# A change to a kernel

A Trainium2 kernel in Tile for eight cores. Each change is traced through the code before it is run; then its result is given, and at the end why.

## The inputs

From the reference program:

~~~python
D_MODEL = 1024
BATCH = 1
SEQ = 1024
DEPTH = 1
HEAD_DIM = 64
N_HEADS_A = 8
N_HEADS_B = 4
N_HEADS_MEM = 4
W_A = N_HEADS_A * HEAD_DIM
W_B = N_HEADS_B * HEAD_DIM
W_M = N_HEADS_MEM * HEAD_DIM
MIX_WIDTH = W_A + W_B + W_M
DILATED_PATTERNS = ((128, 1), (512, 4), (2048, 16))
N_IDX_HEADS = 8
IDX_DIM = 64
TOPK_MAX = 256
N_MEM = 256
Q_BLOCK = 128
RMS_EPS = 1e-6
SPLIT_SIZES = (W_A, W_A, W_A, W_B, HEAD_DIM, HEAD_DIM, W_M, MIX_WIDTH,
               N_IDX_HEADS * IDX_DIM, IDX_DIM, N_IDX_HEADS)
IN_COLS = W_A * 3 + W_B + 2 * HEAD_DIM + W_M + MIX_WIDTH + N_IDX_HEADS * IDX_DIM + IDX_DIM + N_IDX_HEADS
kernel_name = "hybrid_dilated_dsa_memory_block"
_drawn_inputs = setup_float32
def setup_float32(seed: int = 0) -> dict:
    key = jax.random.key(0)
    ks = jax.random.split(key, 8)
    f32 = jnp.float32
    x = jax.random.normal(ks[0], (BATCH, SEQ, D_MODEL), f32)
    mem = jax.random.normal(ks[1], (BATCH, N_MEM, D_MODEL), f32)
    g_in = 1.0 + 0.01 * jax.random.normal(ks[2], (DEPTH, D_MODEL), f32)
    g_mem = 1.0 + 0.01 * jax.random.normal(ks[3], (DEPTH, D_MODEL), f32)
    w_in = jax.random.normal(ks[4], (DEPTH, D_MODEL, IN_COLS), f32) * (D_MODEL ** -0.5)
    w_mem_kv = jax.random.normal(ks[5], (DEPTH, D_MODEL, 2 * W_M), f32) * (D_MODEL ** -0.5)
    w_out = jax.random.normal(ks[6], (DEPTH, MIX_WIDTH, D_MODEL), f32) * (MIX_WIDTH ** -0.5)
    g_final = 1.0 + 0.01 * jax.random.normal(ks[7], (D_MODEL,), f32)
    return {"x": x, "mem": mem, "g_in": g_in, "g_mem": g_mem, "w_in": w_in,
            "w_mem_kv": w_mem_kv, "w_out": w_out, "g_final": g_final}
def setup_float32(seed=0):
    import zlib
    import numpy as np
    out = dict(_drawn_inputs(seed))
    spreads = {}
    factors = {'g_in': 4.214, 'g_mem': 8.0, 'g_final': 5.722}
    for name, (base, spread) in spreads.items():
        noise = np.random.default_rng([zlib.crc32(name.encode()), seed]).standard_normal(out[name].shape)
        drawn = base * np.exp(spread * noise) if base else spread * noise
        out[name] = __import__('jax').numpy.asarray(drawn.astype(out[name].dtype))
    for name, factor in factors.items():
        out[name] = (out[name] * factor).astype(out[name].dtype)
    return out
def setup_inputs():
    return {k: jnp.asarray(v).astype(jnp.bfloat16) for k, v in setup_float32(0).items()}
~~~

## The kernel

This version passes the check below.

~~~python
from contextlib import ExitStack
import numpy as np
import concourse.bass as bass
from concourse import mybir
from concourse.replica_groups import get_cc_xor_peer_info
BF = mybir.dt.bfloat16
FH = mybir.dt.float16
F32 = mybir.dt.float32
AF = mybir.ActivationFunctionType
OP = mybir.AluOpType
AX = mybir.AxisListType
GROUPS = [list(range(8))]
T = 1024
NIT = 6
NEG = -60000.0
def input_shard_spec():
    ax = ("core_a", "core_b", "hbm")
    return {"x": (None, ax, None), "mem": (None, ax, None)}
def _toeplitz():
    q = np.arange(128)[:, None]
    u = np.arange(1024)[None, :]
    d = q - u + 896
    m = ((d >= 0) & (d <= 128)).astype(int) + ((d >= 0) & (d <= 512) & (d % 4 == 0)) + ((d >= 0) & (d % 16 == 0))
    return np.where(m > 0, np.log(np.maximum(m, 1)), NEG).astype(np.float16)
def kernel(tc, ins, outs):
    nc = tc.nc
    x, mem, w, wkv, wo = ins["x"][0], ins["mem"][0], ins["w_in"][0], ins["w_mem_kv"][0], ins["w_out"][0]
    gin, gmem, gfin = ins["g_in"], ins["g_mem"], ins["g_final"]
    pid = nc.sync.partition_id()
    c_id = nc.inline_tensor(np.eye(128, dtype=np.float16), name="c_id")
    c_T = nc.inline_tensor(_toeplitz(), name="c_T")
    kr = np.stack([np.ones(T), np.arange(T)]).astype(np.float16)
    c_kr = nc.inline_tensor(kr, name="c_kr")
    qb = np.zeros((2, 4, 128), np.float16)
    for h in range(4):
        qb[1, h] = 2.0 ** (-2 * (h + 1))
    c_qb = nc.inline_tensor(qb, name="c_qb")
    qa = np.zeros((8, 2, T), np.float16)
    for h in range(8):
        qa[h, 1] = 2.0 ** (-(h + 1))
    c_qa = nc.inline_tensor(qa, name="c_qa")
    tk = (np.arange(8)[:, None] * 128 + np.arange(128)[None]).astype(np.float32)[:, :, None]
    c_tok = nc.inline_tensor(tk, name="c_tok")
    n = np.arange(T)[:, None] + 1.0
    cn = np.where(n > 256, 1.0 / np.sqrt(np.maximum(n - 256, 1.0)), 1e15) * 1.001
    w3 = (cn + 1.001 / 16) * 3.0 ** -(np.arange(NIT + 1) + 1.0)[None]
    tab = np.concatenate([w3[:, :NIT], w3[:, 1:] - w3[:, :NIT], 2 * w3[:, 1:] - w3[:, :NIT], w3[:, :1] - cn, 2 * w3[:, :1] - cn, cn,
                          np.tile(np.arange(8.0)[None], (T, 1))], 1)
    c_w3 = nc.inline_tensor(tab.astype(np.float32).reshape(8, 128, -1), name="c_w3")
    with (
        tc.sbuf_pool(name="sb", bufs=1) as sb,
        tc.sbuf_pool(name="wk", bufs=3) as wk,
        tc.psum_pool(name="pbig", bufs=2) as pbig,
        tc.psum_pool(name="psm", bufs=4) as psm,
        ExitStack() as es,
    ):
        def big(dt=F32):
            return pbig.tile([128, 1024], dt, name="big")
        def small(shape=(128, 512), dt=F32):
            return psm.tile(list(shape), dt, name="small")
        def mm(out, lhsT, rhs, start, stop):
            nc.tensor.matmul(out, lhsT=lhsT, rhs=rhs, start=start, stop=stop)
        def after(load, inst):
            tc.add_manual_dep(load.ins, inst.ins.name,
                              mybir.DependencyInfo(mybir.DependencyClass.Sync, mybir.DependencyReason.DATA),
                              reason="later load")
        ET = mybir.EngineType
        wr = w.rearrange("(k p) c -> p k c", p=128)
        xo = sb.tile([128, 1024], BF, name="xo")
        ident = sb.tile([128, 128], FH, name="ident")
        g16 = sb.tile([16, 128], BF, name="g16")
        wI = sb.tile([128, 8, 584], BF, name="wI")
        mo = sb.tile([32, 1024], BF, name="mo")
        tok = sb.tile([128, 1], F32, name="tok")
        w3t = sb.tile([128, 3 * NIT + 11], F32, name="w3t")
        wB = sb.tile([128, 8, 384], BF, name="wB")
        wA = sb.tile([128, 8, 4, 64], BF, name="wA")
        wM = sb.tile([128, 8, 256], BF, name="wM")
        wKV = sb.tile([128, 8, 512], BF, name="wKV")
        tmask = sb.tile([128, 1024], FH, name="tmask")
        wG = sb.tile([128, 8, 512], BF, name="wG")
        woT = sb.tile([128, 8, 1024], BF, name="woT")
        gf = sb.tile([128, 1024], BF, name="gf")
        gf32 = sb.tile([128, 1024], BF, name="gf32")
        kA = sb.tile([66, 1024], FH, name="kA")
        kB = sb.tile([66, 1024], FH, name="kB")
        qA = sb.tile([66, 1024], FH, name="qA")
        qB = sb.tile([66, 4, 128], FH, name="qB")
        recv1 = sb.tile([128, 8, 128], FH, name="recv1")
        hAll = sb.tile([128, 8, 8, 128], FH, name="hAll")
        recv3 = sb.tile([128, 8, 322], FH, name="recv3")
        rA = sb.tile([128, 8, 64], FH, name="rA")
        yall = [sb.tile([128, 8, 256], BF, name=f"yall{c}") for c in range(4)]
        nhalf = sb.tile([128, 1], F32, name="nhalf")
        nc.gpsimd.memset(nhalf[:], -0.5)
        half = sb.tile([128, 1], F32, name="half")
        nc.gpsimd.memset(half[:], 0.5)
        for c, t in enumerate(yall):
            (nc.vector if c < 3 else nc.gpsimd).memset(t[:, 1:8, :], 0.0)
        es.enter_context(tc.manual_schedule(engines={ET.PE, ET.Activation, ET.DVE, ET.Pool, ET.SP}))
        cc = es.enter_context(tc.collective(
            replica_groups=GROUPS, sems=8,
            shared_outs=[recv1[:], hAll[:], recv3[:], rA[:]] + [t[:] for t in yall]))
        sem = cc.sems
        ld = nc.sync.dma_start
        ld(out=xo[:], in_=x)
        ld(out=ident[:], in_=c_id[:])
        ld(out=g16[0:8, :], in_=gin[0].rearrange("(k p) -> k p", p=128))
        ld(out=g16[8:16, :], in_=gmem[0].rearrange("(k p) -> k p", p=128))
        ld(out=wI[:], in_=wr[:, :, 3200:3784])
        ld(out=tok[:], in_=c_tok[bass.ds(pid, 1), :, :].rearrange("a p b -> (a p) b"))
        ld(out=w3t[:], in_=c_w3[bass.ds(pid, 1), :, :].rearrange("a p b -> (a p) b"))
        ld(out=mo[:], in_=mem)
        ld(out=wB[:], in_=wr[:, :, 1536:1920])
        ld(out=kA[64:66, :], in_=c_kr[:])
        ld(out=kB[64:66, :], in_=c_kr[:])
        ld(out=qA[64:66, :], in_=c_qa[bass.ds(pid, 1), :, :].rearrange("a p b -> (a p) b"))
        ld(out=qB[64:66, :, :], in_=c_qb[:])
        gp = small()
        mm(gp[:, 0:16], g16[:], ident[0:16, 0:16], True, True)
        g32 = sb.tile([128, 2, 8], F32, name="g32")
        def norm_stats(src, n, name):
            junk = sb.tile([n, 1024], BF, name=name + "_j")
            ss = sb.tile([n, 2], F32, name=name + "_ss")
            nc.scalar.activation(junk[:, 0:512], src[:, 0:512], AF.Square, accum_out=ss[:, 0:1])
            nc.vector.tensor_tensor_reduce(out=junk[:, 512:1024], in0=src[:, 512:1024], in1=src[:, 512:1024], scale=1.0,
                                           scalar=1024 * 1e-6, op0=OP.mult, op1=OP.add, accum_out=ss[:, 1:2])
            return ss
        def norm_scale(ss, n, name):
            ms = sb.tile([n, 1], F32, name=name + "_ms")
            nc.vector.tensor_scalar(out=ms[:], in0=ss[:, 0:1], scalar1=ss[:, 1:2], scalar2=1.0 / 1024, op0=OP.add, op1=OP.mult)
            r = sb.tile([n, 1], F32, name=name + "_r")
            nc.gpsimd.tensor_tensor(out=r[:], in0=ms[:], in1=nhalf[0:n, :], op=OP.pow)
            return r
        def scale_rows(src, r, n, name):
            xn = sb.tile([n, 1024], FH, name=name + "_xn")
            for hs in (slice(0, 512), slice(512, 1024)):
                nc.vector.tensor_scalar(out=xn[:, hs], in0=src[:, hs], scalar1=r[:, 0:1], scalar2=None, op0=OP.mult)
            return xn
        def norm_T(src, xn, n, gsel, name):
            hT = sb.tile([128, 8, n], FH, name=name + "_hT")
            pts = [small((128, 4, n), FH), small((128, 2, n), FH), small((128, 2, n), FH)]
            for i, (pt, k0) in enumerate(zip(pts, (0, 4, 6))):
                m = 4 if i == 0 else 2
                for k in range(m):
                    nc.tensor.transpose(pt[:, k, :], xn[:, (k0 + k) * 128:(k0 + k + 1) * 128], ident[0:n, 0:n])
            for pt, k0, m in ((pts[0], 0, 4), (pts[2], 6, 2)):
                nc.vector.tensor_tensor(out=hT[:, k0:k0 + m, :], in0=pt[:],
                                        in1=g32[:, gsel, k0:k0 + m].unsqueeze(2).to_broadcast([128, m, n]), op=OP.mult)
            for k in range(2):
                nc.scalar.activation(hT[:, 4 + k, :], pts[1][:, k, :], AF.Copy, scale=g32[:, gsel, 4 + k:5 + k])
            return hT
        sx = norm_stats(xo, 128, "x")
        rx = norm_scale(sx, 128, "x")
        nc.vector.tensor_copy(g32[:].rearrange("p a b -> p (a b)"), gp[:, 0:16])
        io = sb.tile([128, 1024], F32, name="io")
        nc.gpsimd.iota(io[:], pattern=[[1, 1024]], base=0, channel_multiplier=0, allow_small_or_imprecise_dtypes=True)
        vA = sb.tile([128, 8, 65], FH, name="vA")
        nc.gpsimd.memset(vA[:, :, 64:65], 2.0)
        vM = sb.tile([128, 4, 2, 65], FH, name="vM")
        nc.gpsimd.memset(vM[:, :, :, 64:65], 2.0)
        send3 = sb.tile([128, 322], FH, name="send3")
        nc.gpsimd.memset(send3[64:128, 0:128], 0.0)
        nc.gpsimd.memset(send3[:, 192:194], 2.0)
        hT = norm_T(xo, scale_rows(xo, rx, 128, "x"), 128, 0, "x")
        send1 = sb.tile([128, 128], FH, name="send1")
        ps = small()
        for k in range(8):
            for a in range(2):
                mm(ps[a * 64:a * 64 + 64, 0:128], wI[:, k, 512:576], hT[:, k, :], k == 0, k == 7)
        nc.scalar.copy(send1[:], ps[:, 0:128])
        inc = cc.remote_dma_broadcast_einops(recv1[:], send1[:], remote_sem=sem[0], repeat="R p f -> S p R f")
        cc.wait_inc(sem[0], inc, acquire=[recv1[:]])
        inc = cc.remote_dma_broadcast_einops(hAll[:], hT[:], remote_sem=sem[1], repeat="R p k f -> S p R k f")
        cc.wait_inc(sem[1], inc, acquire=[hAll[:]])
        ps = small()
        for k in range(8):
            mm(ps[:, 0:8], hT[:, k, :], wI[:, k, 576:584], k == 0, k == 7)
        wIs = sb.tile([128, 8], F32, name="wIs")
        nc.vector.tensor_copy(wIs[:], ps[:, 0:8])
        diag = sb.tile([128, 8, 128], FH, name="diag")
        for h in range(8):
            nc.vector.tensor_scalar(out=diag[:, h, :], in0=ident[:], scalar1=wIs[:, h:h + 1], scalar2=None, op0=OP.mult)
        caus = sb.tile([128, 1024], F32, name="caus")
        nc.vector.tensor_scalar(out=caus[:], in0=io[:], scalar1=tok[:, 0:1], scalar2=-1e30, op0=OP.is_gt, op1=OP.mult)
        smm = norm_stats(mo, 32, "m")
        qI = sb.tile([128, 4, 128], FH, name="qI")
        for t in range(4):
            ps = small()
            for k in range(8):
                mm(ps[:, 0:128], wI[:, k, t * 128:(t + 1) * 128], hT[:, k, :], k == 0, k == 7)
            evq = nc.scalar.activation(qI[:, t, :], ps[:, 0:128], AF.Copy, scale=0.125)
        first = ld(out=wKV[:], in_=wkv.rearrange("(k p) c -> p k c", p=128))
        after(first, evq)
        for i, off in enumerate((0, 512, 1024, 2176)):
            ld(out=wA[:, :, i, :], in_=wr[:, :, bass.ds(pid * 64 + off, 64)])
        ld(out=wG[:], in_=wr[:, :, 2688:3200])
        ld(out=wM[:], in_=wr[:, :, 1920:2176])
        ld(out=tmask[:], in_=c_T[:])
        score = [small(), small()]
        rls = {}
        def relu(eng, out, src):
            if eng == "A":
                nc.scalar.activation(out, src, AF.Relu)
            else:
                nc.vector.tensor_scalar(out=out, in0=src, scalar1=0.0, scalar2=None, op0=OP.max)
        def lgt(t):
            pr, c = t // 2, t % 2
            rl = wk.tile([128, 1024], FH, name="rl")
            if t % 3 < 2:
                lg = big()
                pieces = [lg[:, 0:512], lg[:, 512:1024]]
            else:
                pieces = [small()[:], small()[:]]
            for a in range(2):
                mm(pieces[a], qI[a * 64:a * 64 + 64, pr, :], recv1[a * 64:a * 64 + 64, c * 4:(c + 1) * 4, :], True, True)
            if t % 3 < 2:
                relu("AD"[t % 3], rl[:], lg[:])
            else:
                for a in range(2):
                    relu("AD"[a], rl[:, a * 512:(a + 1) * 512], pieces[a])
            rls[t] = rl
        def acc(t):
            pr, c = t // 2, t % 2
            for a in range(2):
                h = pr * 2 + a
                mm(score[c][:], diag[:, h, :], rls[t][:, a * 512:(a + 1) * 512], h == 0, h == 7)
        for t in range(10):
            if t < 8:
                lgt(t)
            if t >= 2:
                acc(t - 2)
            if t == 5:
                rm = norm_scale(smm, 32, "m")
        ssq = sb.tile([128, 2], F32, name="ssq")
        ssb = sb.tile([128, 1024], F32, name="ssb")
        jd = sb.tile([128, 1024], BF, name="jd")
        ja = sb.tile([128, 1024], BF, name="ja")
        for c in range(2):
            cs, ds = slice(c * 512, (c + 1) * 512), slice(512 - c * 512, 1024 - c * 512)
            nc.vector.tensor_tensor(out=ssb[:, cs], in0=score[c][:], in1=caus[:, cs], op=OP.add)
            nc.scalar.activation(ja[:, ds], score[1 - c][:], AF.Square, accum_out=ssq[:, c:c + 1])
        sq = sb.tile([128, 1], F32, name="sq")
        nc.vector.tensor_tensor(out=sq[:], in0=ssq[:, 0:1], in1=ssq[:, 1:2], op=OP.add)
        rt = sb.tile([128, 1], F32, name="rt")
        nc.gpsimd.tensor_tensor(out=rt[:], in0=sq[:], in1=half[:], op=OP.pow)
        wt = sb.tile([128, 3 * NIT + 3], F32, name="wt")
        nc.vector.tensor_scalar(out=wt[:], in0=w3t[:, 0:3 * NIT + 3], scalar1=rt[:, 0:1], scalar2=None, op0=OP.mult)
        sect = {"p1": wt[:, 3 * NIT:3 * NIT + 1], "p2": wt[:, 3 * NIT + 1:3 * NIT + 2]}
        sh = wt[:, 3 * NIT + 2:3 * NIT + 3]
        ssp = sb.tile([128, 1024], F32, name="ssp")
        def count(i):
            c2 = wk.tile([128, 1], F32, name="c2")
            nc.scalar.activation(ja[:], ssb[:], AF.Sign, bias=sect["p2"], scale=-1.0, accum_out=c2[:])
            c1 = wk.tile([128, 1], F32, name="c1")
            nc.vector.tensor_scalar(out=jd[:], in0=ssb[:], scalar1=sect["p1"], scalar2=None, op0=OP.is_ge, op1=OP.add, accum_out=c1[:])
            sect["c"] = c1, c2
        def narrow(i):
            (c1, c2), p1, wi = sect["c"], sect["p1"], wt[:, i:i + 1]
            q1 = wk.tile([128, 1], F32, name="q1")
            q2 = wk.tile([128, 1], F32, name="q2")
            if i < NIT - 1:
                nc.vector.tensor_tensor(out=q2[:], in0=p1, in1=wt[:, 2 * NIT + i:2 * NIT + i + 1], op=OP.add)
                nc.vector.tensor_tensor(out=q1[:], in0=p1, in1=wt[:, NIT + i:NIT + i + 1], op=OP.add)
            else:
                nc.vector.tensor_tensor(out=q2[:], in0=p1, in1=sh, op=OP.add)
                nc.vector.tensor_scalar(out=q1[:], in0=p1, scalar1=wi, scalar2=sh, op0=OP.subtract, op1=OP.add)
            a1 = wk.tile([128, 1], F32, name="a1")
            nc.vector.tensor_scalar(out=a1[:], in0=c1[:], scalar1=255.5, scalar2=wi, op0=OP.is_ge, op1=OP.mult)
            a2 = wk.tile([128, 1], F32, name="a2")
            nc.vector.tensor_scalar(out=a2[:], in0=c2[:], scalar1=512.5, scalar2=wi, op0=OP.is_le, op1=OP.mult)
            n1 = wk.tile([128, 1], F32, name="n1")
            n2 = wk.tile([128, 1], F32, name="n2")
            nc.vector.scalar_tensor_tensor(out=n2[:], in0=a1[:], scalar=a2[:, 0:1], in1=q2[:], op0=OP.add, op1=OP.add)
            nc.vector.scalar_tensor_tensor(out=n1[:], in0=a1[:], scalar=a2[:, 0:1], in1=q1[:], op0=OP.add, op1=OP.add)
            sect["p1"], sect["p2"] = n1[:, 0:1], n2[:, 0:1]
        mn = scale_rows(mo, rm, 32, "m")
        count(0)
        ps = small()
        for k in range(8):
            mm(ps[0:64, 0:128], wB[:, k, 256:320], hT[:, k, :], k == 0, k == 7)
        for k in range(8):
            mm(ps[:, 128:192], hT[:, k, :], wB[:, k, 320:384], k == 0, k == 7)
        nc.scalar.copy(send3[0:64, 0:128], ps[0:64, 0:128])
        nc.scalar.copy(send3[:, 128:192], ps[:, 128:192])
        ps = small()
        for t in range(2):
            for k in range(8):
                mm(ps[:, t * 128:(t + 1) * 128], wB[:, k, t * 128:(t + 1) * 128], hT[:, k, :], k == 0, k == 7)
        dv = qB[0:64, :, :].rearrange("p (t a) f -> p t a f", a=2)
        for a in range(2):
            nc.scalar.activation(dv[:, :, a, :], ps[a * 64:a * 64 + 64, 0:256].rearrange("p (t f) -> p t f", t=2), AF.Copy, scale=0.125)
        mT = norm_T(mo, mn, 32, 1, "m")
        ps = small()
        for j in range(4):
            for k in range(8):
                mm(ps[:, j * 32:(j + 1) * 32], wKV[:, k, j * 128:(j + 1) * 128], mT[:, k, :], k == 0, k == 7)
        ev3 = nc.scalar.copy(send3[:, 194:322], ps[:, 0:128])
        after(ld(out=woT[:], in_=wo.rearrange("(k p) c -> p k c", p=128)), ev3)
        ld(out=gf[:], in_=gfin[:].unsqueeze(0).to_broadcast([128, 1024]))
        inc = cc.remote_dma_broadcast_einops(recv3[:], send3[:], remote_sem=sem[2], repeat="R p f -> S p R f")
        cc.wait_inc(sem[2], inc, acquire=[recv3[:]])
        nc.gpsimd.tensor_scalar(out=ssp[:], in0=ssb[:], scalar1=sh, scalar2=None, op0=OP.add)
        gA = sb.tile([128, 8, 64], FH, name="gA")
        gs = sb.tile([128, 512], FH, name="gs")
        qM = sb.tile([128, 2, 128], FH, name="qM")
        vMT = sb.tile([128, 2, 256], FH, name="vMT")
        nc.gpsimd.tensor_copy(kB[0:64, :].rearrange("p (r f) -> p r f", r=8), recv3[0:64, :, 0:128])
        nc.gpsimd.tensor_copy(vMT[:].rearrange("p t (r f) -> p t r f", r=8), recv3[:, :, 258:322].rearrange("p r (t f) -> p t r f", t=2))
        wqk = wA[:].rearrange("p k a c -> p k (a c)")
        def f_qk(c):
            ps = small()
            for k in range(8):
                mm(ps[:], wqk[:, k, 0:128], hAll[:, c * 4:(c + 1) * 4, k, :], k == 0, k == 7)
            nc.scalar.activation(qA[0:64, c * 512:(c + 1) * 512], ps[0:64, :], AF.Copy, scale=0.125)
            nc.scalar.copy(kA[0:64, c * 512:(c + 1) * 512], ps[64:128, :])
        def silu2(dst, t, g):
            nc.gpsimd.tensor_tensor(out=t[:], in0=t[:], in1=g[:], op=OP.mult)
            nc.gpsimd.tensor_tensor(out=dst, in0=t[:], in1=g[:], op=OP.add)
        def f_v(c):
            ps = small((128, 4, 128))
            for b in range(4):
                for k in range(8):
                    mm(ps[:, b, :], hAll[:, c * 4 + b, k, :], wqk[:, k, 128:256], k == 0, k == 7)
            t1 = wk.tile([128, 4, 64], FH, name="th2")
            t2 = wk.tile([128, 4, 64], FH, name="th3")
            nc.scalar.copy(vA[:, c * 4:(c + 1) * 4, 0:64], ps[:, :, 0:64])
            nc.scalar.activation(t1[:], ps[:, :, 64:128], AF.Tanh, scale=0.5)
            nc.scalar.copy(t2[:], ps[:, :, 64:128])
            silu2(gA[:, c * 4:(c + 1) * 4, :], t1, t2)
        def f_gate():
            ps = small()
            for k in range(8):
                mm(ps[:], hT[:, k, :], wG[:, k, :], k == 0, k == 7)
            t1 = sb.tile([128, 512], FH, name="th1")
            t2 = sb.tile([128, 512], FH, name="th4")
            nc.scalar.activation(t1[:], ps[:], AF.Tanh, scale=0.5)
            nc.scalar.copy(t2[:], ps[:])
            silu2(gs[:], t1, t2)
        def f_m():
            ps = small()
            for t in range(2):
                for k in range(8):
                    mm(ps[:, t * 128:(t + 1) * 128], wM[:, k, t * 128:(t + 1) * 128], hT[:, k, :], k == 0, k == 7)
            nc.scalar.activation(qM[:].rearrange("p t f -> p (t f)"), ps[:, 0:256], AF.Copy, scale=0.125)
            pt = small((128, 4, 128), FH)
            for t in range(2):
                for b in range(2):
                    nc.tensor.transpose(pt[:, t * 2 + b, :], vMT[:, t, b * 128:(b + 1) * 128], ident[:])
            for b in range(2):
                nc.scalar.copy(vM[:, :, b, 0:64].rearrange("p (t a) f -> p t a f", a=2),
                               pt[:, :, :].rearrange("p (t b) (a f) -> p t b a f", b=2, a=2)[:, :, b])
        oBM = sb.tile([128, 512], FH, name="oBM")
        oA = sb.tile([128, 8, 64], FH, name="oA")
        seq = [("A", i) for i in range(8)] + [("M", 0)] + [("B", i) for i in range(4)]
        st = {}
        ON_DVE = (4, 6, 8, 10)
        def u_S(j):
            kind, i = seq[j]
            S = big()
            P = wk.tile([128, 1024], FH, name="P")
            if kind == "M":
                for h in range(4):
                    hp = slice((h % 2) * 64, (h % 2) * 64 + 64)
                    co = 194 + (h // 2) * 32
                    mm(S[:, (h // 2) * 256 + (h % 2) * 512:(h // 2) * 256 + (h % 2) * 512 + 256], qM[hp, h // 2, :], recv3[hp, :, co:co + 32], True, True)
                nm = wk.tile([128, 4], F32, name="nm4")
                nc.vector.tensor_reduce(out=nm[:], in_=S[:].rearrange("p (h m) -> p h m", h=4), axis=AX.X, op=OP.max, negate=True)
                for s in range(4):
                    nc.scalar.activation(P[:, s * 256:(s + 1) * 256], S[:, s * 256:(s + 1) * 256], AF.Exp, bias=nm[:, s:s + 1], scale=1.0)
                nb = 8
            else:
                if kind == "A":
                    q, kk, nb, mask = qA[:, i * 128:(i + 1) * 128], kA, i + 1, tmask[:, 1024 - (i + 1) * 128:1024]
                else:
                    q, kk, nb, mask = qB[:, i, :], kB, 8, sel[:]
                n = nb * 128
                for c0 in range(0, n, 512):
                    c1 = min(n, c0 + 512)
                    mm(S[:, c0:c1], q, kk[:, c0:c1], True, True)
                nm = wk.tile([128, 1], F32, name="nm")
                sm = wk.tile([128, 1024], F32, name="sm")
                nc.vector.tensor_tensor_reduce(out=sm[:, 0:n], in0=S[:, 0:n], in1=mask, scale=-1.0, scalar=3e38,
                                               op0=OP.add, op1=OP.min, accum_out=nm[:])
                for c0 in range(0, n, 512 if j == len(seq) - 1 else 1024):
                    c1 = min(n, c0 + (512 if j == len(seq) - 1 else 1024))
                    nc.scalar.activation(P[:, c0:c1], sm[:, c0:c1], AF.Exp, bias=nm[:, 0:1], scale=-1.0)
            st[j] = (P, nb)
        def u_T(j):
            P, nb = st[j]
            if j >= len(seq) - 2:
                pt = big(FH)[:].rearrange("p (b f) -> p b f", b=8)
            else:
                pt = small((128, 8, 128), FH)[:]
            for b in range(nb):
                nc.tensor.transpose(pt[:, b, :], P[:, b * 128:(b + 1) * 128], ident[:])
            PT = wk.tile([128, 8, 128], FH, name="PT")
            if j == len(seq) - 1:
                nc.vector.tensor_copy(PT[:, 0:4, :], pt[:, 0:4, :])
                nc.vector.tensor_copy(PT[:, 4:8, :], pt[:, 4:8, :])
            elif j in ON_DVE:
                nc.vector.tensor_copy(PT[:, 0:nb, :], pt[:, 0:nb, :])
            else:
                nc.scalar.copy(PT[:, 0:nb, :], pt[:, 0:nb, :])
            st[j] = (PT, nb)
        Os = {}
        def u_PV(j):
            kind, i = seq[j]
            PT, nb = st[j]
            grp = 2 if kind == "B" else 4 if kind == "A" else 1
            ng = 2 if kind == "B" else 4
            if i % grp == 0:
                O = small((128, ng, 65))
                Os[0] = O
            O = Os[0]
            if kind == "M":
                for s in range(4):
                    h = (s % 2) * 2 + s // 2
                    for b in range(2):
                        mm(O[:, h, :], PT[:, s * 2 + b, :], vM[:, h, b, :], b == 0, b == 1)
            else:
                for b in range(nb):
                    v = vA[:, b, :] if kind == "A" else recv3[:, b, 128:193]
                    mm(O[:, i % grp, :], PT[:, b, :], v, b == 0, b == nb - 1)
            if i % grp == grp - 1:
                if kind == "A":
                    gate, dst = gA[:, i - 3:i + 1, :], oA[:, i - 3:i + 1, :]
                else:
                    o = 256 if kind == "M" else (i - 1) * 64
                    gate = gs[:, o:o + ng * 64].rearrange("p (h f) -> p h f", h=ng)
                    dst = oBM[:, o:o + ng * 64].rearrange("p (h f) -> p h f", h=ng)
                pend.append((kind, ng, O, gate, dst))
        pend = []
        def flush():
            while pend:
                kind, ng, O, gate, dst = pend.pop()
                rl = wk.tile([128, ng, 1], F32, name="rl_")
                nc.vector.reciprocal(rl[:], O[:, :, 64:65])
                on = wk.tile([128, ng, 64], FH, name="on")
                nc.vector.tensor_tensor(out=on[:], in0=O[:, :, 0:64], in1=rl[:].to_broadcast([128, ng, 64]), op=OP.mult)
                (nc.vector if kind == "B" else nc.gpsimd).tensor_tensor(out=dst, in0=on[:], in1=gate, op=OP.mult)
        def step(j):
            if j < len(seq):
                u_S(j)
            if j >= 2:
                u_T(j - 2)
            flush()
            if j >= 3:
                u_PV(j - 3)
        narrow(0)
        count(1)
        f_qk(0)
        narrow(1)
        count(2)
        f_qk(1)
        narrow(2)
        count(3)
        f_v(0)
        narrow(3)
        count(4)
        f_v(1)
        step(0)
        narrow(4)
        count(5)
        step(1)
        f_gate()
        narrow(5)
        lo, hi = sect["p1"], sect["p2"]
        below = sb.tile([128, 1024], F32, name="below")
        nlt = sb.tile([128, 1], F32, name="nlt")
        nc.scalar.activation(ja[:], ssp[:], AF.Sign, bias=hi, scale=-1.0, accum_out=nlt[:])
        nc.vector.scalar_tensor_tensor(out=below[:], in0=ssp[:], scalar=hi, in1=ssp[:], op0=OP.is_lt, op1=OP.mult)
        step(2)
        top = sb.tile([128, 8], F32, name="top")
        nc.vector.max(out=top[:], in_=below[:])
        f_m()
        step(3)
        rk = sb.tile([128, 1], F32, name="rk")
        nc.vector.tensor_scalar(out=rk[:], in0=nlt[:], scalar1=0.5, scalar2=-257.0, op0=OP.mult, op1=OP.add)
        oh = sb.tile([128, 8], F32, name="oh")
        th = sb.tile([128, 1], F32, name="th")
        nc.vector.scalar_tensor_tensor(out=oh[:], in0=w3t[:, 3 * NIT + 3:3 * NIT + 11], scalar=rk[:, 0:1], in1=top[:], op0=OP.is_equal, op1=OP.mult, accum_out=th[:])
        step(4)
        nc.vector.tensor_tensor(out=th[:], in0=th[:], in1=lo, op=OP.max)
        sel = sb.tile([128, 1024], FH, name="sel")
        nc.vector.tensor_scalar(out=sel[:], in0=ssp[:], scalar1=th[:, 0:1], scalar2=NEG, op0=OP.is_lt, op1=OP.mult)
        for j in range(5, 12):
            step(j)
            if j == 10:
                flush()
                inc = cc.remote_dma_broadcast_einops(rA[:], oA[:], remote_sem=sem[3], rearrange="R p S f -> S p R f")
                cc.wait_inc(sem[3], inc, acquire=[rA[:]])
        nc.gpsimd.tensor_scalar(out=gf32[:], in0=gf[:], scalar1=32.0, scalar2=None, op0=OP.mult)
        step(12)
        oT = sb.tile([128, 8, 128], FH, name="oT")
        y = [small(), small()]
        def tr(dst, src, n):
            pt = big(FH)[:].rearrange("p (b f) -> p b f", b=8)
            for j in range(n):
                nc.tensor.transpose(pt[:, j, :], src[:, j * 128:(j + 1) * 128], ident[:])
            nc.scalar.copy(dst, pt[:, 0:n, :])
        def ym(j, c, stop=False):
            mm(y[c][:], oT[:, j, :], woT[:, j, c * 512:(c + 1) * 512], False, stop)
        for c in range(2):
            mm(y[c][:], ident[:], xo[:, c * 512:(c + 1) * 512], True, False)
        u_T(11)
        flush()
        u_PV(10)
        tr(oT[:, 6:8, :], oBM[:, 256:512], 2)
        for j in (6, 7):
            for c in range(2):
                ym(j, c)
        flush()
        u_T(12)
        tr(oT[:, 0:4, :], rA[:].rearrange("p r f -> p (r f)"), 4)
        u_PV(11)
        tr(oT[:, 4:5, :], oBM[:, 0:128], 1)
        u_PV(12)
        for j in (0, 1, 2, 3, 4):
            for c in range(2):
                ym(j, c)
        flush()
        tr(oT[:, 5:6, :], oBM[:, 128:256], 1)
        ssy = sb.tile([128, 2], F32, name="ssy")
        jy = sb.tile([128, 1024], BF, name="jy")
        for c in range(2):
            cs = slice(c * 512, (c + 1) * 512)
            ym(5, c, stop=True)
            nc.scalar.activation(jy[:, cs], y[c][:], AF.Square, accum_out=ssy[:, c:c + 1])
        msy = sb.tile([128, 1], F32, name="msy")
        nc.vector.tensor_scalar(out=msy[:], in0=ssy[:, 0:1], scalar1=ssy[:, 1:2], scalar2=1024 * 1e-6, op0=OP.add, op1=OP.add)
        ry = sb.tile([128, 1], F32, name="ry")
        nc.gpsimd.tensor_tensor(out=ry[:], in0=msy[:], in1=nhalf[:], op=OP.pow)
        yo = [sb.tile([128, 256], BF, name=f"yo{c}") for c in range(4)]
        for c in range(4):
            cs = slice(c * 256, (c + 1) * 256)
            nc.vector.scalar_tensor_tensor(out=yo[c][:], in0=y[c // 2][:, (c % 2) * 256:(c % 2) * 256 + 256], scalar=ry[:, 0:1], in1=gf32[:, cs], op0=OP.mult, op1=OP.mult)
        for arm in tc.SwitchCoreId([ET.Pool], n=128):
            rank = arm.logical % 8
            base = arm.logical - rank
            if rank:
                peer = get_cc_xor_peer_info(arm.logical, rank, node_id_4=arm.node_id_4)
                for c in range(4):
                    cc.remote_dma(yall[c][:, rank, :], yo[c][:], remote_sem=sem[4 + c], pid=peer.peer_pid,
                                  routing_id=peer.peer_routing_id, dma_engine_mask=peer.peer_dma_mask)
            else:
                cc.wait_entry_barrier(synchronizes=[t[:] for t in yall])
                tot = 0
                for r in range(1, 8):
                    tot += bin(get_cc_xor_peer_info(base + r, r, node_id_4=arm.node_id_4).peer_dma_mask).count("1")
                for c in range(4):
                    cc.wait_inc(sem[4 + c], tot, acquire=[yall[c][:]])
        ov = outs[0][0].rearrange("(r p) c -> p r c", p=128)
        for c in range(4):
            ld(out=ov[:, 0, c * 256:(c + 1) * 256], in_=yo[c][:])
        for c in range(4):
            ld(out=ov[:, 1:8, c * 256:(c + 1) * 256], in_=yall[c][:, 1:8, :])
~~~

## The check

Each version is built for the chip and then run in the instruction-level simulator with its race detector on. The run must end, and the outputs must be finite and agree with the reference within bounds. A version can fail by a data race, a semaphore race, a deadlock, NaN or inf, wrong values, a read of memory that it has not written, or a refusal by the build. The simulator fills memory that was never written with NaN and refuses most reads of bytes that still belong to an earlier tile. Tile gives a tile its slot at its first write; tiles of one tag take their slots in the order in which the code first writes them, while other ready work may be reordered; a deadlock over slots is found when the kernel is built.

## Change 1, to the kernel above

~~~diff
--- before.py
+++ after.py
@@ -81,11 +81,10 @@
         wG = sb.tile([128, 8, 512], BF, name="wG")
         woT = sb.tile([128, 8, 1024], BF, name="woT")
         gf = sb.tile([128, 1024], BF, name="gf")
-        gf32 = sb.tile([128, 1024], BF, name="gf32")
-        kA = sb.tile([66, 1024], FH, name="kA")
-        kB = sb.tile([66, 1024], FH, name="kB")
-        qA = sb.tile([66, 1024], FH, name="qA")
-        qB = sb.tile([66, 4, 128], FH, name="qB")
+        kA = sb.tile([128, 1024], FH, name="kA")
+        kB = sb.tile([128, 1024], FH, name="kB")
+        qA = sb.tile([128, 1024], FH, name="qA")
+        qB = sb.tile([128, 4, 128], FH, name="qB")
         recv1 = sb.tile([128, 8, 128], FH, name="recv1")
         hAll = sb.tile([128, 8, 8, 128], FH, name="hAll")
         recv3 = sb.tile([128, 8, 322], FH, name="recv3")
@@ -97,6 +96,8 @@
         nc.gpsimd.memset(half[:], 0.5)
         for c, t in enumerate(yall):
             (nc.vector if c < 3 else nc.gpsimd).memset(t[:, 1:8, :], 0.0)
+        for t in (kA[64:128, :], kB[64:128, :], qA[64:128, :], qB[64:128, :, :]):
+            nc.vector.memset(t, 0.0)
         es.enter_context(tc.manual_schedule(engines={ET.PE, ET.Activation, ET.DVE, ET.Pool, ET.SP}))
         cc = es.enter_context(tc.collective(
             replica_groups=GROUPS, sems=8,
@@ -274,7 +275,7 @@
             nc.vector.scalar_tensor_tensor(out=n2[:], in0=a1[:], scalar=a2[:, 0:1], in1=q2[:], op0=OP.add, op1=OP.add)
             nc.vector.scalar_tensor_tensor(out=n1[:], in0=a1[:], scalar=a2[:, 0:1], in1=q1[:], op0=OP.add, op1=OP.add)
             sect["p1"], sect["p2"] = n1[:, 0:1], n2[:, 0:1]
-        mn = scale_rows(mo, rm, 32, "m")
+        nc.gpsimd.tensor_scalar(out=ssp[:], in0=ssb[:], scalar1=sh, scalar2=None, op0=OP.add)
         count(0)
         ps = small()
         for k in range(8):
@@ -290,17 +291,19 @@
         dv = qB[0:64, :, :].rearrange("p (t a) f -> p t a f", a=2)
         for a in range(2):
             nc.scalar.activation(dv[:, :, a, :], ps[a * 64:a * 64 + 64, 0:256].rearrange("p (t f) -> p t f", t=2), AF.Copy, scale=0.125)
-        mT = norm_T(mo, mn, 32, 1, "m")
-        ps = small()
-        for j in range(4):
-            for k in range(8):
-                mm(ps[:, j * 32:(j + 1) * 32], wKV[:, k, j * 128:(j + 1) * 128], mT[:, k, :], k == 0, k == 7)
-        ev3 = nc.scalar.copy(send3[:, 194:322], ps[:, 0:128])
-        after(ld(out=woT[:], in_=wo.rearrange("(k p) c -> p k c", p=128)), ev3)
-        ld(out=gf[:], in_=gfin[:].unsqueeze(0).to_broadcast([128, 1024]))
-        inc = cc.remote_dma_broadcast_einops(recv3[:], send3[:], remote_sem=sem[2], repeat="R p f -> S p R f")
-        cc.wait_inc(sem[2], inc, acquire=[recv3[:]])
-        nc.gpsimd.tensor_scalar(out=ssp[:], in0=ssb[:], scalar1=sh, scalar2=None, op0=OP.add)
+        def f_kv():
+            mT = norm_T(mo, scale_rows(mo, rm, 32, "m"), 32, 1, "m")
+            ps = small()
+            for j in range(4):
+                for k in range(8):
+                    mm(ps[:, j * 32:(j + 1) * 32], wKV[:, k, j * 128:(j + 1) * 128], mT[:, k, :], k == 0, k == 7)
+            ev3 = nc.scalar.copy(send3[:, 194:322], ps[:, 0:128])
+            after(ld(out=woT[:], in_=wo.rearrange("(k p) c -> p k c", p=128)), ev3)
+            ld(out=gf[:], in_=gfin[:].unsqueeze(0).to_broadcast([128, 1024]))
+            inc = cc.remote_dma_broadcast_einops(recv3[:], send3[:], remote_sem=sem[2], repeat="R p f -> S p R f")
+            cc.wait_inc(sem[2], inc, acquire=[recv3[:]])
+            nc.gpsimd.tensor_copy(kB[0:64, :].rearrange("p (r f) -> p r f", r=8), recv3[0:64, :, 0:128])
+            nc.gpsimd.tensor_copy(vMT[:].rearrange("p t (r f) -> p t r f", r=8), recv3[:, :, 258:322].rearrange("p r (t f) -> p t r f", t=2))
         gA = sb.tile([128, 8, 64], FH, name="gA")
         gs = sb.tile([128, 512], FH, name="gs")
         qM = sb.tile([128, 2, 128], FH, name="qM")
@@ -455,15 +458,15 @@
         f_qk(1)
         narrow(2)
         count(3)
-        f_v(0)
+        f_kv()
         narrow(3)
         count(4)
-        f_v(1)
+        f_v(0)
         step(0)
         narrow(4)
         count(5)
+        f_v(1)
         step(1)
-        f_gate()
         narrow(5)
         lo, hi = sect["p1"], sect["p2"]
         below = sb.tile([128, 1024], F32, name="below")
@@ -471,6 +474,7 @@
         nc.scalar.activation(ja[:], ssp[:], AF.Sign, bias=hi, scale=-1.0, accum_out=nlt[:])
         nc.vector.scalar_tensor_tensor(out=below[:], in0=ssp[:], scalar=hi, in1=ssp[:], op0=OP.is_lt, op1=OP.mult)
         step(2)
+        f_gate()
         top = sb.tile([128, 8], F32, name="top")
         nc.vector.max(out=top[:], in_=below[:])
         f_m()
@@ -490,7 +494,6 @@
                 flush()
                 inc = cc.remote_dma_broadcast_einops(rA[:], oA[:], remote_sem=sem[3], rearrange="R p S f -> S p R f")
                 cc.wait_inc(sem[3], inc, acquire=[rA[:]])
-        nc.gpsimd.tensor_scalar(out=gf32[:], in0=gf[:], scalar1=32.0, scalar2=None, op0=OP.mult)
         step(12)
         oT = sb.tile([128, 8, 128], FH, name="oT")
         y = [small(), small()]
@@ -506,35 +509,40 @@
         u_T(11)
         flush()
         u_PV(10)
+        flush()
         tr(oT[:, 6:8, :], oBM[:, 256:512], 2)
+        u_T(12)
         for j in (6, 7):
             for c in range(2):
                 ym(j, c)
-        flush()
-        u_T(12)
+        u_PV(11)
         tr(oT[:, 0:4, :], rA[:].rearrange("p r f -> p (r f)"), 4)
-        u_PV(11)
-        tr(oT[:, 4:5, :], oBM[:, 0:128], 1)
         u_PV(12)
-        for j in (0, 1, 2, 3, 4):
+        for j in (0, 1):
             for c in range(2):
                 ym(j, c)
         flush()
+        tr(oT[:, 4:5, :], oBM[:, 0:128], 1)
+        for j in (2, 3):
+            for c in range(2):
+                ym(j, c)
         tr(oT[:, 5:6, :], oBM[:, 128:256], 1)
+        for c in range(2):
+            ym(4, c)
         ssy = sb.tile([128, 2], F32, name="ssy")
         jy = sb.tile([128, 1024], BF, name="jy")
         for c in range(2):
             cs = slice(c * 512, (c + 1) * 512)
             ym(5, c, stop=True)
-            nc.scalar.activation(jy[:, cs], y[c][:], AF.Square, accum_out=ssy[:, c:c + 1])
+            nc.scalar.activation(jy[:, cs], y[c][:], AF.Square, scale=1.0 / 32, accum_out=ssy[:, c:c + 1])
         msy = sb.tile([128, 1], F32, name="msy")
-        nc.vector.tensor_scalar(out=msy[:], in0=ssy[:, 0:1], scalar1=ssy[:, 1:2], scalar2=1024 * 1e-6, op0=OP.add, op1=OP.add)
+        nc.vector.tensor_scalar(out=msy[:], in0=ssy[:, 0:1], scalar1=ssy[:, 1:2], scalar2=1e-6, op0=OP.add, op1=OP.add)
         ry = sb.tile([128, 1], F32, name="ry")
         nc.gpsimd.tensor_tensor(out=ry[:], in0=msy[:], in1=nhalf[:], op=OP.pow)
         yo = [sb.tile([128, 256], BF, name=f"yo{c}") for c in range(4)]
         for c in range(4):
             cs = slice(c * 256, (c + 1) * 256)
-            nc.vector.scalar_tensor_tensor(out=yo[c][:], in0=y[c // 2][:, (c % 2) * 256:(c % 2) * 256 + 256], scalar=ry[:, 0:1], in1=gf32[:, cs], op0=OP.mult, op1=OP.mult)
+            nc.vector.scalar_tensor_tensor(out=yo[c][:], in0=y[c // 2][:, (c % 2) * 256:(c % 2) * 256 + 256], scalar=ry[:, 0:1], in1=gf[:, cs], op0=OP.mult, op1=OP.mult)
         for arm in tc.SwitchCoreId([ET.Pool], n=128):
             rank = arm.logical % 8
             base = arm.logical - rank
~~~

### Trace

1. The diff, in order.
- `gf32` goes. `kA`, `kB`, `qA`, `qB` grow from 66 to 128 partitions, and four vector memsets of rows 64:128 are added before the manual schedule.
- `mn = scale_rows(...)` leaves the place before `count(0)`; the `ssp` add takes its place.
- The memory k/v block, the `woT` and `gf` loads, the `sem[2]` broadcast and its wait move into `f_kv()`, with the copies into `kB` and `vMT`.
- `f_kv()` runs after `count(3)`; `f_v(0)`, `f_v(1)` and `f_gate` run later.
- The tail reorders `flush`, `u_T(12)`, `u_PV(11)`, `u_PV(12)`, the `tr` and `ym` calls.
- Square gains `scale=1.0 / 32`, eps becomes 1e-6, and `gf` replaces `gf32`.

2. Contraction widths. `q = qA[:, i * 128:(i + 1) * 128]` and `kA[:, c0:c1]` now both have 128 rows. Do rows 66..127 hold unwritten bytes? `for t in (kA[64:128, :], kB[64:128, :], qA[64:128, :], qB[64:128, :, :])` zeroes them. Rows 64:66 are then loaded by `ld(out=kA[64:66, :], in_=c_kr[:])` and its three sisters. The memsets are traced first on the same bytes, so Tile adds the write-after-write wait for each load. Rows 0:64 come from `f_qk` for A, and from the `dv` activations and `f_kv`'s copy for B. Every row has a writer, and the extra products are 0 times 0.

3. Legality and space. The memsets start at partition 64, cover 64 partitions and are in SBUF. A 66-partition tile already reserved its bytes on all 128 partitions, and 2 KiB of `gf32` is freed, so no sum is needed.

4. The early `ssp`. `nc.gpsimd.tensor_scalar(out=ssp[:], in0=ssb[:], scalar1=sh, ...)` needs `ssb` (two DVE adds), `sh` (column 20 of `wt`) and the `ssp` tile. All are written or created above it. Readers come after `narrow(5)`, and neither `ssb` nor `wt` is rewritten. Every operand is SBUF, as GpSimd requires.

5. Names in `f_kv`. It uses `vMT`, created after the `def` but before the call following `count(3)`. `rm` is made at `t == 5`, and `mo` is never rewritten. `send3[:, 194:322]` is the last part of `send3`; columns 0:192 come from ACT copies before `f_qk(0)`, columns 192:194 from a memset, and rows 64:128 of columns 0:128 from another. The broadcast follows all of them in code, so its source is complete.

6. Could Pool's wait on `sem[2]` hold up its own send? Pool runs the `ssp` add, the broadcast, the wait, two copies, then `silu2`. The send needs DVE `scale_rows`, PE transposes, DVE/ACT evacuation, matmuls and the ACT copy `ev3`. None needs a Pool instruction after the wait; `rm`'s pow is earlier. `count` and `narrow` use only ACT and DVE. All eight cores run the same order, so every peer sends. `sem[0..3]` each still carry one broadcast and `sem[4..7]` the final `cc.remote_dma` sends, and no increment changes owner.

7. Readers of `recv3`. First are the two copies behind the wait, then `f_m` through `vMT`, `u_S(8)` and `u_PV(9)` onward. `f_kv` precedes all, so `acquire=[recv3[:]]` and tracked dependencies cover them. `kB[0:64]` is first read in `u_S(9)`.

8. PSUM slots in the middle. "small" has 4 banks, "big" 2 x 2 banks. After `f_qk(1)`, `f_kv` opens three transposed tiles and one `ps`. `f_qk`'s tiles are released by ACT copies already in ACT's order. The three close through `norm_T`'s two DVE multiplies and two ACT copies, placed after `count(3)` and before `narrow(3)`. DVE issues `scale_rows` before those multiplies, so there is no cycle. Next come `f_v(0)`, `f_v(1)`, `u_T(0)`, `f_gate` and `f_m`'s two: each is evacuated by ACT inside its own function. The first long holder is O, at `u_PV(0)` in `step(3)`, as the code still orders it.

9. Work slots. `f_kv` uses no `wk` tag, so `c1`, `c2` of `count(3)` remain in one of three slots until `narrow(3)`. `th2`/`th3` are used twice with three slots. This closes.

10. Late consumers. `gA` blocks 0..3 are needed at the flush in `step(7)`, after both `f_v`. `vA` block 0 is needed in `step(3)`. `gs` is first needed by the M flush in `step(12)`; `f_gate` comes after `step(2)`.

11. Tail slots. Small: `step(11)` opens pt(9), O(8); `step(12)` opens pt(10), O(9); then y0, y1, whose predecessors are evacuated by `step(12)`'s end. O for B2 in `u_PV(11)` takes a slot that is also evacuated by `step(12)`'s end. Big: S(11), S(12), pt(11), tr 6:8, pt(12), tr 0:4, tr 4, tr 5. pt(12) follows ACT's copy of pt(11); tr 0:4 follows ACT's copy of tr 6:8; tr 4 follows the two DVE copies of pt(12). Does the new flush after `u_PV(10)` block those? DVE waits there for PV(10), which needs PT(10), copied in `step(12)`, and otherwise only work that the code orders earlier. No circle.

12. Tail values. PV(10) has i = 1, so o = 0 and the new flush writes `oBM[:, 0:128]` before `tr(oT[:, 4:5, :], oBM[:, 0:128], 1)`. PV(12) has i = 3, o = 128; its flush precedes `tr(oT[:, 5:6, :], oBM[:, 128:256], 1)`. One entry is pending each time. The `ym` order is 6, 7, 0, 1, 2, 3, 4, 5: each once per c, 5 with stop. Each y owns a bank and starts with the identity matmul, so no other group's start clears its bits; the Trainium skill's PSUM page makes that clearing bank-wide, which separate banks avoid.

13. Final norm. Square of y/32 sums to sum(y²)/1024; adding 1e-6 and taking the power -0.5 equals 32 times the old factor, and the factor 32 on `gf` is gone. The two agree. `gf`'s load in `f_kv` is its only write, tracked before the read.

14. Forecast. The riskiest new access is the 128-row matmul over `kA`/`qA`/`kB`/`qB`, closed by the memsets of rows 64:128. The moved wait on `sem[2]` is next, closed because the send needs nothing later on Pool. No fault remains, so a pass is expected.

Verdict before the run: it passes the check (chance of passing: 90 in 100).

### Result

The version read memory that it had not written, or went out of bounds.

~~~text
concourse.bass_interp.WorkerFailure: Worker process crashed during simulation: 1 (exit code 1), 2 (exit code 1), 3 (exit code 1), 4 (exit code 1), 5 (exit code 1), 6 (exit code 1), 7 (exit code 1), 8 (exit code 1)
Worker 1 raised RuntimeError: Attempt to read data for sbuf tensor recv3_129 (id: 27) accessed memory that's uninitialized
(The other workers' errors are in this exception's `raised`, and on stderr.)
~~~

## Trying a fix

The message names a read of `recv3_129` (id 27) whose bytes are uninitialized; Worker 1 reports it, and workers 1 to 8 all crashed. Change 1 added the two Pool copies from `recv3` into `kB` and `vMT` inside `f_kv`, but deleted no line after `vMT = sb.tile(...)`. The original two copies therefore still run at top level, before `f_kv()` is called after `count(3)`. Moving the `sem[2]` broadcast and its `wait_inc` into `f_kv` set off the fault: at the old copies `recv3` has no writer and no announced count, so nothing holds them. A repair must leave every `recv3` read behind that announcement. Deleting the old pair does this and keeps the delayed exchange; the pair in `f_kv` already fills both targets. No other moved statement was left behind.

~~~diff
--- before.py
+++ after.py
@@ -309,6 +309,4 @@
         qM = sb.tile([128, 2, 128], FH, name="qM")
         vMT = sb.tile([128, 2, 256], FH, name="vMT")
-        nc.gpsimd.tensor_copy(kB[0:64, :].rearrange("p (r f) -> p r f", r=8), recv3[0:64, :, 0:128])
-        nc.gpsimd.tensor_copy(vMT[:].rearrange("p t (r f) -> p t r f", r=8), recv3[:, :, 258:322].rearrange("p r (t f) -> p t r f", t=2))
         wqk = wA[:].rearrange("p k a c -> p k (a c)")
         def f_qk(c):
~~~

After the deletion, the first `recv3` readers are the copies in `f_kv`, which follow the broadcast and `acquire=[recv3[:]]`. They still precede `f_m` and `u_S(9)`, so `vMT` and `kB` are filled in time. No slot, byte total or semaphore count changes. The remaining risk is a second fault hidden by the early crash, chiefly in the reordered PSUM tail or the rescaled final norm; recounting both finds no cycle and no wrong factor. Chance of passing: 91 in 100.

The patched version passed the check.

The pass confirms that the leftover pair of copies was the fault and that behind it the check finds no second fault in the reordered tail or the rescaled norm; the patched version was not run on a chip. Change 1 does delete lines further down, such as `gf32`'s multiply; what it left in place is the pair of copies directly after `vMT = sb.tile(...)`. The patch cures the read of unwritten bytes: it removes the readers and adds no order. The delayed exchange and the rest of change 1 stay, and no overlap is given up. No other place needs mending.

## Why change 1 failed

`wait_inc` guards this core's later accesses to the acquired buffer, and a read placed before it in the code is not covered. Before the change, the broadcast and its wait stood at top level above the two copies, so the same lines were safe.

On a chip (not run) the code suggests no wrong result: the stale values in `kB[0:64, :]` and `vMT` are overwritten by the identical Pool copies in `f_kv`, on the same start partitions, before any reader. So only the checker objects.

The trace in hindsight. Step 7 went wrong: "First are the two copies behind the wait". Step 1 had already said that the copies into `kB` and `vMT` move into `f_kv()`, treating added lines as moved lines. The diff shows them only with a plus. Searching the printed kernel for reads of `recv3` and striking out the minus lines would have left two reads ahead of the `f_kv()` call. Step 5 checked that `vMT` exists before the call and passed right beside them.

Step 6 also treats the `sem[2]` wait as an instruction on Pool. By default `wait_inc` executes nothing and holds no engine; this core's later accesses to `recv3` wait. Its no-deadlock finding stands. Step 6's Pool list also omits the two stale copies, which come after the `ssp` add and before the broadcast. Step 14's "No fault remains" is false for the same reason.

To carry over. When a diff moves a receive and its `wait_inc` into a function called later, list every read of the received buffer in the resulting file, and match each line that seems moved with an actual minus line.
